# Two-layer trunk with windowed attention, causal convolution and gated delta-rule mixers

A Trainium2 kernel in Tile, and a series of changes to it. Each change is traced through the code, then its result is given.

The kernel transposes x into channel-major form. For each of two layers it projects it through `w_in` with weights and activations split into F32R high and low parts, so each product is three `PE.matmul` calls accumulated in PSUM. Mixers c (delta rule) and a (attention) run inline, while mixer b (a 31-tap convolution with layer norm and a pointwise product) is a generator that `bg.pump` advances between weight granules and `bg.drain()` finishes. The gated mixer outputs are multiplied by `w_out` and added to the residual kept in `xscr`. SBUF tiles come from tags with fixed slot counts, such as nine "big", four "bt" and three "mid". Tile orders the engines by the accesses to each tile and hands a slot on after the last access of its holder.

## The inputs

The reference program's inputs, by name, type and shape:

~~~text
x: float32 [1, 256, 2048]
positions: int32 [1, 256]
norm_w: float32 [2, 2048]
w_in: float32 [2, 2048, 6668]
q_norm_w: float32 [2, 64]
k_norm_w: float32 [2, 64]
sinks: float32 [2, 12]
b_conv_w: float32 [2, 31, 512]
b_conv_b: float32 [2, 512]
b_ln_w: float32 [2, 512]
b_ln_b: float32 [2, 512]
b_pw_w: float32 [2, 512, 512]
b_pw_b: float32 [2, 512]
c_conv_w: float32 [2, 4, 2304]
c_a_log: float32 [2, 6]
c_dt_bias: float32 [2, 6]
c_onorm_w: float32 [2, 128]
w_out: float32 [2, 2048, 2048]
~~~

## The kernel

This version passes the check below.

~~~python
import math
from contextlib import ExitStack
import concourse.bass as bass
import concourse.tile as tile
from concourse import mybir
from concourse._compat import with_exitstack
F32 = mybir.dt.float32
F32R = mybir.dt.float32r
I32 = mybir.dt.int32
AF = mybir.ActivationFunctionType
ALU = mybir.AluOpType
AX = mybir.AxisListType
PSUM = bass.MemoryType.PSUM
DRAM = bass.MemoryType.DRAM
P = 128
T = 256
D = 2048
KT = D // P
DEPTH = 2
EPS = 1e-6
HA, HKV, DA = 12, 4, 64
HC, DC = 6, 128
BT = 4
KB = 31
KC = 4
QA0, KA0, VA0, ZA0 = 0, 768, 1024, 1280
UB0, ZB0 = 2048, 3072
QC0, KC0, VC0 = 3584, 4352, 5120
BA0, ZC0 = 5888, 5900
NEG = -1.0e30
MAGIC = 12582912.0
TWO_PI = 2.0 * math.pi
CW1 = 6.28125
CW2 = 0.0019350051879882812
CW3 = TWO_PI - CW1 - CW2
PI_LOW = 3.1415925
INV_FREQ = [500000.0 ** (-(2.0 * j) / 16.0) for j in range(8)]
class Background:
    def __init__(self):
        self.chain, self.fill = [], []
    def pump(self, budget):
        for tasks in (self.chain, self.fill):
            while budget > 0 and tasks:
                try:
                    budget -= next(tasks[0])
                except StopIteration:
                    tasks.pop(0)
    def run_chain(self):
        while self.chain:
            for _ in self.chain.pop(0):
                pass
    def drain(self):
        self.pump(1e30)
@with_exitstack
def hybrid_trunk(ctx: ExitStack, tc: tile.TileContext, x, positions, norm_w, w_in, q_norm_w,
                 k_norm_w, sinks, b_conv_w, b_conv_b, b_ln_w, b_ln_b, b_pw_w, b_pw_b, c_conv_w,
                 c_a_log, c_dt_bias, c_onorm_w, w_out, out, dbg=None):
    nc = tc.nc
    V, S, G, PE = nc.vector, nc.scalar, nc.gpsimd, nc.tensor
    const = ctx.enter_context(tc.tile_pool(name="const", bufs=1))
    wp = ctx.enter_context(tc.tile_pool(name="wp", bufs=4))
    xp = ctx.enter_context(tc.tile_pool(name="xp", bufs=1))
    mp = ctx.enter_context(tc.tile_pool(name="mp", bufs=1))
    cp = ctx.enter_context(tc.tile_pool(name="cp", bufs=2))
    dp = ctx.enter_context(tc.tile_pool(name="dp", bufs=1, space=DRAM))
    pacc = ctx.enter_context(tc.tile_pool(name="pacc", bufs=3, space=PSUM))
    pmx = ctx.enter_context(tc.tile_pool(name="pmx", bufs=5, space=PSUM))
    uid = [0]
    def nm(s):
        uid[0] += 1
        return f"{s}_{uid[0]}"
    def big(shape, s, dt=F32):
        return mp.tile(shape, dt, tag="big", bufs=NBIG, name=nm(s))
    def mid(shape, s, dt=F32):
        return mp.tile(shape, dt, tag="mid", bufs=NMID, name=nm(s))
    def bt_(shape, s, dt=F32):
        return mp.tile(shape, dt, tag="bt", bufs=NB, name=nm(s))
    def prj(shape, s, dt=F32):
        return mp.tile(shape, dt, tag=s, bufs=2, name=nm(s))
    def sml(shape, s, dt=F32):
        return mp.tile(shape, dt, tag="sml", bufs=NSML, name=nm(s))
    def cmp_(shape, s, dt=F32):
        return cp.tile(shape, dt, tag=s, bufs=2, name=nm(s))
    def bank(shape, s):
        return pmx.tile(shape, F32, tag="mx", name=nm(s))
    NBIG, NB, NMID, NSML, WB = 9, 4, 3, 8, 3
    def show(name, ap):
        if dbg is not None and name in dbg:
            nc.sync.dma_start(dbg[name], ap)
    ident = const.tile([P, P], F32, name="ident")
    G.memset(ident, 0.0)
    G.affine_select(out=ident, in_=ident, pattern=[[-1, P]], compare_op=ALU.not_equal, fill=1.0,
                    base=0, channel_multiplier=1)
    ones = const.tile([P, P], F32, name="ones")
    G.memset(ones, 1.0)
    onesr = const.tile([P, P], F32R, name="onesr")
    V.tensor_copy(onesr, ones)
    ucum = const.tile([P, P], F32, name="ucum")
    G.affine_select(out=ucum, in_=ones, pattern=[[1, P]], compare_op=ALU.is_ge, fill=0.0, base=0,
                    channel_multiplier=-1)
    lstr = const.tile([P, P], F32R, name="lstr")
    tmpc = prj([P, P], "ca")
    G.affine_select(out=tmpc, in_=ones, pattern=[[-1, P]], compare_op=ALU.is_gt, fill=0.0, base=0,
                    channel_multiplier=1)
    V.tensor_copy(lstr, tmpc)
    mask16 = const.tile([P, 4, 2, 16], F32, name="mask16")
    G.memset(mask16, 0.0)
    G.memset(mask16[:, :, 1, :], 1.0)
    G.affine_select(out=mask16, in_=mask16, pattern=[[-32, 4], [0, 2], [0, 16]],
                    compare_op=ALU.is_ge, fill=0.0, base=0, channel_multiplier=1)
    G.affine_select(out=mask16, in_=mask16, pattern=[[32, 4], [0, 2], [0, 16]],
                    compare_op=ALU.is_ge, fill=0.0, base=15, channel_multiplier=-1)
    amask = const.tile([P, 2, P], F32, name="amask")
    G.memset(amask, 0.0)
    G.affine_select(out=amask[:, 0, :], in_=amask[:, 0, :], pattern=[[1, P]],
                    compare_op=ALU.is_gt, fill=NEG, base=0, channel_multiplier=-1)
    G.affine_select(out=amask[:, 1, :], in_=amask[:, 1, :], pattern=[[-1, P]],
                    compare_op=ALU.is_ge, fill=NEG, base=0, channel_multiplier=1)
    mean_b = const.tile([P, P], F32, name="mean_b")
    G.memset(mean_b, 1.0 / 512.0)
    expo = const.tile([P, 2, 64], F32, name="expo")
    G.memset(expo[:, 0, :], -0.5)
    G.memset(expo[:, 1, :], 0.5)
    def power(dst, src, half, n):
        e = expo[:, half, :n]
        if len(src.shape) == 3:
            e = e.rearrange("p (a b) -> p a b", a=src.shape[1])
        G.tensor_tensor(dst, src, e, ALU.pow)
    prow = const.tile([66, P], F32, name="prow")
    for r0, a, r in ((0, norm_w, 32), (32, b_conv_b, 8), (40, b_ln_w, 8), (48, b_ln_b, 8),
                     (56, b_pw_b, 8), (64, c_onorm_w, 2)):
        S.dma_start(prow[r0:r0 + r, :], a.rearrange("l (k p) -> (l k) p", p=P))
    brow = mid([DEPTH * KB, 512], "brow")
    S.dma_start(brow, b_conv_w.rearrange("l k c -> (l k) c"))
    crow = [big([DEPTH * KC, 9 * P], "crow") for _ in range(2)]
    for i in range(2):
        S.dma_start(crow[i], c_conv_w.rearrange("l k c -> (l k) c")[:, 9 * P * i:9 * P * (i + 1)])
    qkw = const.tile([P, 2, DEPTH, DA], F32, name="qkw")
    S.dma_start(qkw[:, 0], q_norm_w.partition_broadcast(P))
    S.dma_start(qkw[:, 1], k_norm_w.partition_broadcast(P))
    snk = const.tile([P, DEPTH, HA], F32, name="snk")
    S.dma_start(snk, sinks.partition_broadcast(P))
    alog = const.tile([P, DEPTH, HC], F32, name="alog")
    S.dma_start(alog, c_a_log.partition_broadcast(P))
    dtb = const.tile([P, DEPTH, HC], F32, name="dtb")
    S.dma_start(dtb, c_dt_bias.partition_broadcast(P))
    posi = const.tile([P, 2], I32, name="posi")
    S.dma_start(posi, positions.rearrange("o (t p) -> p (o t)", p=P), allow_slow_non_contiguous=True)
    prm = const.tile([P, 66], F32, name="prm")
    cbt = const.tile([P, BT, DEPTH * KB], F32, name="cbt")
    cct = const.tile([P, 18, DEPTH * KC], F32, name="cct")
    def small_params():
        pt = bank([P, 512], "pt")
        PE.transpose(pt[:, :66], prow[:66, :], ident[:66, :66])
        V.tensor_copy(prm, pt[:, :66])
        pt = bank([P, BT, DEPTH * KB], "pt")
        for i in range(BT):
            PE.transpose(pt[:, i, :], brow[:, i * P:(i + 1) * P], ident[:62, :62])
        V.tensor_copy(cbt, pt)
        pt = bank([P, 18, DEPTH * KC], "pt")
        for i in range(18):
            PE.transpose(pt[:, i, :], crow[i // 9][:, (i % 9) * P:(i % 9 + 1) * P], ident[:8, :8])
        V.tensor_copy(cct, pt)
        V.tensor_scalar(prm[:, 40:56], prm[:, 40:56], 0.5, None, ALU.mult)
        V.tensor_scalar(qkw[:, 0], qkw[:, 0], DA ** -0.5, None, ALU.mult)
        S.activation(alog, alog, AF.Exp)
    cs = const.tile([P, 2, 2, 8], F32, name="cs")
    def rope_tables():
        posf = cmp_([P, 2], "posf")
        V.tensor_copy(posf, posi)
        invf = cmp_([P, 8], "invf")
        for j in range(8):
            G.memset(invf[:, j:j + 1], INV_FREQ[j])
        ang = cmp_([P, 2, 8], "ang")
        V.tensor_tensor(ang, posf.unsqueeze(2).to_broadcast([P, 2, 8]),
                        invf.unsqueeze(1).to_broadcast([P, 2, 8]), ALU.mult)
        for which, shift in ((0, math.pi / 2), (1, 0.0)):
            n = cmp_([P, 2, 8], "rn")
            r = cmp_([P, 2, 8], "rr")
            V.tensor_scalar(n, ang, 1.0 / TWO_PI, shift / TWO_PI, ALU.mult, ALU.add)
            V.tensor_scalar(n, n, MAGIC, None, ALU.add)
            V.tensor_scalar(n, n, MAGIC, None, ALU.subtract)
            V.scalar_tensor_tensor(r, n, -CW1, ang, ALU.mult, ALU.add)
            V.scalar_tensor_tensor(r, n, -CW2, r, ALU.mult, ALU.add)
            V.scalar_tensor_tensor(r, n, -CW3, r, ALU.mult, ALU.add)
            if shift:
                V.tensor_scalar(r, r, shift, None, ALU.add)
            V.tensor_scalar(r, r, PI_LOW, -PI_LOW, ALU.min, ALU.max)
            S.activation(cs[:, which], r, AF.Sin)
    def stage(parts, n):
        st = wp.tile([P, 8 * 268], F32, tag="st", bufs=3, name=nm("st"))
        v = st[:, :8 * n].rearrange("p (k c) -> p k c", k=8)
        for c0, src in parts:
            nc.sync.dma_start(v[:, :, c0:c0 + src.shape[2]], src)
        return v
    def split(v):
        k, n = v.shape[1], v.shape[2]
        hi = wp.tile([P, 4 * 268], F32R, tag="wh", bufs=WB, name=nm("wh"))
        lo = wp.tile([P, 4 * 268], F32R, tag="wl", bufs=WB, name=nm("wl"))
        hi = hi[:, :k * n].rearrange("p (k c) -> p k c", k=k)
        lo = lo[:, :k * n].rearrange("p (k c) -> p k c", k=k)
        S.activation(hi, v, AF.Copy)
        V.tensor_tensor(lo, v, hi.bitcast(F32), ALU.subtract)
        return hi, lo
    bg = Background()
    BUD = {"ub": 1.2, "va": 1.3, "c": 0.5, "a": 1.2, "g": 1.2, "out": 1.3}
    ACT_TAPS = 3
    IMM = True
    def mm3(acc, wh, wl, ah, al, first, last):
        PE.matmul(acc, wh, ah, start=first, stop=False, skip_group_check=True)
        PE.matmul(acc, wh, al, start=False, stop=False, skip_group_check=True)
        PE.matmul(acc, wl, ah, start=False, stop=last, skip_group_check=True)
    def granules(parts_of):
        for s in range(2):
            v, = [stage(*parts_of(s))]
            for g in range(2):
                yield 8 * s + 4 * g, split(v[:, 4 * g:4 * g + 4, :])
    def channel_block(src, col, act, kind):
        acc = pacc.tile([P, 2, T], F32, tag="acc", name=nm("acc"))
        w = src.rearrange("(k p) c -> p k c", p=P)
        for k0, (hi, lo) in granules(
                lambda s: ([(0, w[:, 8 * s:8 * s + 8, col:col + 256])], 256)):
            for c in range(2):
                cc = slice(c * P, (c + 1) * P)
                for k in range(4):
                    ah, al = act(k0 + k)
                    mm3(acc[:, c, :], hi[:, k, cc], lo[:, k, cc], ah, al,
                        k0 + k == 0 and c == 0, k0 + k == KT - 1)
            bg.pump(BUD[kind])
        return acc
    def token_block(src, cols, act, kind):
        n = sum(b for _, b in cols)
        accs = [pacc.tile([P, 512], F32, tag="acc", name=nm("acc")) for _ in range(2)]
        w = src.rearrange("(k p) c -> p k c", p=P)
        if n <= 268:
            def parts(s):
                r, c0 = [], 0
                for a, b in cols:
                    r.append((c0, w[:, 8 * s:8 * s + 8, a:a + b]))
                    c0 += b
                return r, n
            gr = granules(parts)
            step = 4
        else:
            col = cols[0][0]
            def gen():
                for s in range(4):
                    st = wp.tile([P, 8 * 268], F32, tag="st", bufs=3, name=nm("st"))
                    v = st[:, :2048].rearrange("p (k c) -> p k c", k=4)
                    nc.sync.dma_start(v, w[:, 4 * s:4 * s + 4, col:col + 512])
                    for g in range(2):
                        yield 4 * s + 2 * g, split(v[:, 2 * g:2 * g + 2, :])
            gr = gen()
            step = 2
        for k0, (hi, lo) in gr:
            for k in range(step):
                ah, al = act(k0 + k)
                for tb in range(2):
                    ts = slice(tb * P, (tb + 1) * P)
                    acc = accs[tb][:, :n]
                    f, e = k0 + k == 0, k0 + k == KT - 1
                    PE.matmul(acc, ah[:, ts], hi[:, k, :], start=f, stop=False)
                    PE.matmul(acc, ah[:, ts], lo[:, k, :], start=False, stop=False)
                    PE.matmul(acc, al[:, ts], hi[:, k, :], start=False, stop=e)
            bg.pump(BUD[kind])
        return accs
    xscr = dp.tile([KT // 2, P, 2 * T], F32, name="xscr")
    xh, xl, ssq = {}, {}, {}
    def set_x(l, i, xt):
        nc.sync.dma_start(xscr[i], xt.rearrange("p a t -> p (a t)"))
        for c in range(2):
            k = 2 * i + c
            nw = prm[:, l * KT + k:l * KT + k + 1]
            h = xp.tile([P, T], F32R, tag=f"xh{k}", name=nm("xh"))
            lo = xp.tile([P, T], F32R, tag=f"xl{k}", name=nm("xl"))
            S.activation(h, xt[:, c, :], AF.Copy, scale=nw)
            V.scalar_tensor_tensor(lo, xt[:, c, :], nw, h.bitcast(F32), ALU.mult, ALU.subtract)
            xh[k], xl[k] = h, lo
        sq = mid([P, 2, T], "sq")
        S.activation(sq, xt, AF.Square)
        if i == 0:
            acc = cp.tile([P, 2, T], F32, tag="ssq", bufs=1, name=nm("ssq"))
            ssq[l] = acc
            G.tensor_copy(acc, sq)
        else:
            G.tensor_tensor(ssq[l], ssq[l], sq, ALU.add)
    def row_of(col, f, name):
        dg = mid([P, 2, P], "dg")
        for tb in range(2):
            V.tensor_scalar(dg[:, tb, :], ident, col[:, tb:tb + 1], f, ALU.mult, ALU.mult)
        ps = bank([P, T], "rowp")
        PE.matmul(ps, ones, dg.rearrange("p a t -> p (a t)"), start=True, stop=True)
        r = cp.tile([P, T], F32, tag=name, bufs=1, name=nm(name)) if name == "hrow" else \
            mid([P, T], name)
        V.tensor_copy(r, ps)
        return r
    def norm_scale(l):
        ps = bank([P, 2], "ssp")
        for tb in range(2):
            for c in range(2):
                PE.matmul(ps[:, tb:tb + 1], ssq[l][:, c, tb * P:(tb + 1) * P], ones[:, 0:1],
                          start=(c == 0), stop=(c == 1))
        m = cmp_([P, 2], "msq")
        V.tensor_scalar(m, ps, 1.0 / D, EPS, ALU.mult, ALU.add)
        rstd = cmp_([P, 2], "rstd")
        power(rstd, m, 0, 2)
        return rstd, row_of(rstd, 0.5, "hrow")
    def bc2(row):
        return row.unsqueeze(1).to_broadcast([P, 2, T])
    def half_silu(dst, hx):
        th = prj([P, 2, T], "th")
        S.activation(th, hx, AF.Tanh)
        V.scalar_tensor_tensor(dst, th, 1.0, hx, ALU.add, ALU.mult)
    def layer(l):
        win, wout = w_in[l], w_out[l]
        act = lambda k: (xh[k], xl[k])
        scale = {}
        def get_scale():
            if not scale:
                scale["rstd"], scale["hrow"] = norm_scale(l)
            return scale["rstd"], scale["hrow"]
        def proj(col, kind, z=None):
            acc = channel_block(win, col, act, kind)
            _, hrow = get_scale()
            if z is None:
                z = prj([P, 2, T], "z")
            V.tensor_tensor(z, acc, bc2(hrow), ALU.mult)
            return z
        res = {}
        bh = bt_([P, BT, T], "bh")
        for i in range(2):
            proj(UB0 + 256 * i, "ub", bh[:, 2 * i:2 * i + 2, :])
        for i in range(2):
            g = proj(UB0 + 512 + 256 * i, "ub")
            th = prj([P, 2, T], "th")
            S.activation(th, g, AF.Tanh)
            bi = bh[:, 2 * i:2 * i + 2, :]
            V.scalar_tensor_tensor(bi, th, 1.0, bi, ALU.add, ALU.mult)
        show(f"bh{l}", bh)
        bg.fill.append(mixer_b(l, bh, res))
        accs = token_block(win, [(VA0, 256), (BA0, 12)], act, "va")
        rstd, hrow = get_scale()
        va = mp.tile([P, 2, HKV, DA], F32, tag="va", bufs=1, name=nm("va"))
        ba = cmp_([P, 2, 2 * HC], "ba")
        for tb in range(2):
            S.activation(va[:, tb].rearrange("p h d -> p (h d)"), accs[tb][:, :256], AF.Copy,
                         scale=rstd[:, tb:tb + 1])
            S.activation(ba[:, tb, :], accs[tb][:, 256:268], AF.Copy, scale=rstd[:, tb:tb + 1])
        beta2, g = c_scalars(l, ba)
        show(f"g{l}", g)
        kT = big([P, HC, T], "ckT")
        ssk = cmp_([P, 2, HC], "ssk")
        ssqq = cmp_([P, 2, HC], "ssqq")
        def conv(ct, z, dst):
            ca = prj([P, 2, T], "ca")
            for c in range(2):
                w = cct[:, ct + c, l * KC:(l + 1) * KC]
                S.activation(ca[:, c, :], z[:, c, :], AF.Copy, scale=w[:, 3:4])
                for s in range(1, 4):
                    V.scalar_tensor_tensor(ca[:, c, s:], z[:, c, :T - s], w[:, 3 - s:4 - s],
                                           ca[:, c, s:], ALU.mult, ALU.add)
            half_silu(dst, ca)
        def sums(src, dst, h0):
            ps = bank([P, 2, 2, DC], "tsum")
            for c in range(2):
                for tb in range(2):
                    PE.transpose(ps[:, c, tb, :], src[:, h0 + c, tb * P:(tb + 1) * P], ident)
            for c in range(2):
                for tb in range(2):
                    junk = cmp_([P, DC], "junk")
                    S.activation(junk, ps[:, c, tb, :], AF.Square,
                                 accum_out=dst[:, tb, h0 + c:h0 + c + 1])
        def qk_block(blk):
            accs = token_block(win, [(512 * blk, 512)], act, "a")
            for tb in range(2):
                r = rstd[:, tb:tb + 1]
                if blk == 0:
                    S.activation(qs[:, tb, 0:8, :].rearrange("p h d -> p (h d)"), accs[tb],
                                 AF.Copy, scale=r)
                else:
                    S.activation(qs[:, tb, 8:12, :].rearrange("p h d -> p (h d)"),
                                 accs[tb][:, :256], AF.Copy, scale=r)
                    S.activation(ks[:, tb].rearrange("p h d -> p (h d)"), accs[tb][:, 256:],
                                 AF.Copy, scale=r)
                sq = mid([P, 8, DA], "asq")
                S.activation(sq.rearrange("p h d -> p (h d)"), accs[tb], AF.Square, scale=r)
                V.tensor_reduce(ssa[:, tb, 8 * blk:8 * blk + 8], sq, AX.X, ALU.add)
        for i in range(3):
            z = proj(KC0 + 256 * i, "c")
            conv(6 + 2 * i, z, kT[:, 2 * i:2 * i + 2, :])
            sums(kT, ssk, 2 * i)
        sk = cmp_([P, 2, HC], "sk")
        V.tensor_scalar(sk, ssk, EPS, None, ALU.add)
        nk = cmp_([P, 2, HC], "nk")
        power(nk, sk, 1, 2 * HC)
        tj = cmp_([P, 2, HC], "tj")
        V.reciprocal(tj, sk)
        V.scalar_tensor_tensor(tj, tj, 0.5, beta2, ALU.mult, ALU.mult)
        qT = big([P, HC, T], "cqT")
        for i in range(3):
            z = proj(QC0 + 256 * i, "c")
            conv(2 * i, z, qT[:, 2 * i:2 * i + 2, :])
            sums(qT, ssqq, 2 * i)
        vr = big([P, 2, HC, DC], "cvr")
        for i in range(3):
            z = proj(VC0 + 256 * i, "c")
            vt = mid([P, 2, T], "vt")
            conv(12 + 2 * i, z, vt)
            ps = bank([P, 2, 2, DC], "vtp")
            for c in range(2):
                for tb in range(2):
                    PE.transpose(ps[:, c, tb, :], vt[:, c, tb * P:(tb + 1) * P], ident)
            V.tensor_tensor(
                vr[:, :, 2 * i:2 * i + 2, :].rearrange("p t h d -> p h t d"), ps,
                nk[:, :, 2 * i:2 * i + 2].rearrange("p t h -> p h t").unsqueeze(3)
                .to_broadcast([P, 2, 2, DC]), ALU.mult)
        show(f"kT{l}", kT)
        show(f"qT{l}", qT)
        show(f"vr{l}", vr)
        for _ in mixer_c(l, qT, kT, vr, tj, g, ssqq, res):
            pass
        qs = big([P, 2, HA, DA], "aqs")
        ks = mid([P, 2, HKV, DA], "aks")
        ssa = cmp_([P, 2, HA + HKV], "ssa")
        for blk in range(2):
            qk_block(blk)
        for _ in mixer_a(l, qs, ks, va, ssa, res):
            pass
        y = {}
        for key, n, col, k0 in (("c", 6, ZC0, 10), ("a", 6, ZA0, 0), ("b", 4, ZB0, 6)):
            new = bt_ if key == "b" else big
            if key == "b":
                bg.drain()
            yh = new([P, n, T], "yh" + key, F32R)
            yl = new([P, n, T], "yl" + key, F32R)
            for i in range(n // 2):
                z = proj(col + 256 * i, "g")
                half_silu(z, z)
                cc = slice(2 * i, 2 * i + 2)
                V.tensor_tensor(z, z, res[key][:, cc, :], ALU.mult)
                S.activation(yh[:, cc, :], z, AF.Copy)
                V.tensor_tensor(yl[:, cc, :], z, yh[:, cc, :].bitcast(F32), ALU.subtract)
                for c in range(2):
                    y[k0 + 2 * i + c] = (yh[:, 2 * i + c, :], yl[:, 2 * i + c, :])
        for i in range(KT // 2):
            xt = xp.tile([P, 2, T], F32, tag="xt", bufs=3, name=nm("xt"))
            nc.scalar.dma_start(xt.rearrange("p a t -> p (a t)"), xscr[i])
            acc = channel_block(wout, 256 * i, lambda k: y[k], "out")
            V.tensor_tensor(xt, xt, acc, ALU.add)
            if l + 1 < DEPTH:
                set_x(l + 1, i, xt)
            else:
                ps = bank([P, 2, 2, P], "otp")
                for tb in range(2):
                    for c in range(2):
                        PE.transpose(ps[:, tb, c, :], xt[:, c, tb * P:(tb + 1) * P], ident)
                ot = mid([P, 2, 256], "ot")
                S.activation(ot, ps.rearrange("p t c q -> p t (c q)"), AF.Copy)
                nc.sync.dma_start(
                    out[0].rearrange("(t p) c -> p t c", p=P)[:, :, 256 * i:256 * i + 256], ot)
    def mixer_b(l, h, res):
        acc = bt_([P, BT, T], "bacc")
        for k in range(KB - 1, -1, -1):
            s = KB - 1 - k
            on_act = s % ACT_TAPS == 1
            if on_act:
                pr = bt_([P, BT, T], "bpr")
            for i in range(BT):
                w = cbt[:, i, l * KB + k:l * KB + k + 1]
                if s == 0:
                    S.activation(acc[:, i, :], h[:, i, :], AF.Identity, scale=w,
                                 bias=prm[:, 32 + l * BT + i:33 + l * BT + i])
                elif on_act:
                    S.activation(pr[:, i, s:], h[:, i, :T - s], AF.Copy, scale=w)
                else:
                    V.scalar_tensor_tensor(acc[:, i, s:], h[:, i, :T - s], w, acc[:, i, s:],
                                           ALU.mult, ALU.add)
                    yield 0.38
            if on_act:
                V.tensor_tensor(acc[:, :, s:], acc[:, :, s:], pr[:, :, s:], ALU.add)
                yield 1.1
        show(f"bconv{l}", acc)
        s2 = mid([P, 2, T], "s2")
        V.tensor_tensor(s2, acc[:, 0:2, :], acc[:, 2:4, :], ALU.add)
        mu = bank([P, T], "mu")
        for c in range(2):
            PE.matmul(mu, mean_b, s2[:, c, :], start=(c == 0), stop=(c == 1))
        V.tensor_tensor(acc, acc, mu.unsqueeze(1).to_broadcast([P, BT, T]), ALU.subtract)
        yield 1.8
        sq = bt_([P, BT, T], "bsq")
        S.activation(sq, acc, AF.Square)
        V.tensor_tensor(sq[:, 0:2, :], sq[:, 0:2, :], sq[:, 2:4, :], ALU.add)
        ps = bank([P, 2], "bss")
        for tb in range(2):
            for c in range(2):
                PE.matmul(ps[:, tb:tb + 1], sq[:, c, tb * P:(tb + 1) * P], mean_b[:, 0:1],
                          start=(c == 0), stop=(c == 1))
        m = cmp_([P, 2], "bvar")
        V.tensor_scalar(m, ps, EPS, None, ALU.add)
        r = cmp_([P, 2], "brs")
        power(r, m, 0, 2)
        row = row_of(r, 1.0, "brow")
        yield 1.5
        V.tensor_tensor(acc, acc, row.unsqueeze(1).to_broadcast([P, BT, T]), ALU.mult)
        yield 1.1
        sh = bt_([P, BT, T], "bsh", F32R)
        sl = bt_([P, BT, T], "bsl", F32R)
        for i in range(BT):
            c = l * BT + i
            S.activation(acc[:, i, :], acc[:, i, :], AF.Identity, bias=prm[:, 48 + c:49 + c],
                         scale=prm[:, 40 + c:41 + c])
        for i in range(2):
            cc = slice(2 * i, 2 * i + 2)
            half_silu(acc[:, cc, :], acc[:, cc, :])
            S.activation(sh[:, cc, :], acc[:, cc, :], AF.Copy)
            V.tensor_tensor(sl[:, cc, :], acc[:, cc, :], sh[:, cc, :].bitcast(F32), ALU.subtract)
            yield 1.5
        w = b_pw_w[l].rearrange("(k p) c -> p k c", p=P)
        o = bt_([P, BT, T], "ob")
        for half in range(2):
            st = wp.tile([P, 8 * 268], F32, tag="st", bufs=3, name=nm("st"))
            v = st[:, :1024].rearrange("p (k c) -> p k c", k=4)
            nc.sync.dma_start(v, w[:, :, 256 * half:256 * half + 256])
            wh, wl = split(v)
            ps = bank([P, 2, T], "pwp")
            for c in range(2):
                for k in range(4):
                    cc = slice(c * P, (c + 1) * P)
                    mm3(ps[:, c, :], wh[:, k, cc], wl[:, k, cc], sh[:, k, :], sl[:, k, :],
                        c == 0 and k == 0, k == 3)
            for c in range(2):
                i = 2 * half + c
                S.activation(o[:, i, :], ps[:, c, :], AF.Identity,
                             bias=prm[:, 56 + l * BT + i:57 + l * BT + i])
            yield 1.5
        show(f"ob{l}", o)
        res["b"] = o
    def c_scalars(l, ba):
        beta2 = cmp_([P, 2, HC], "beta2")
        S.activation(beta2, ba[:, :, 0:HC], AF.Tanh, scale=0.5)
        V.tensor_scalar(beta2, beta2, 1.0, None, ALU.add)
        xa = cmp_([P, 2, HC], "xa")
        V.tensor_tensor(xa, ba[:, :, HC:], dtb[:, l].unsqueeze(1).to_broadcast([P, 2, HC]),
                        ALU.add)
        na = cmp_([P, 2, HC], "na")
        V.scalar_tensor_tensor(na, xa, -1.0, xa, ALU.mult, ALU.min)
        u = cmp_([P, 2, HC], "ua")
        S.activation(u, na, AF.Exp)
        yv = cmp_([P, 2, HC], "ya")
        V.tensor_scalar(yv, u, 1.0, None, ALU.add)
        ln = cmp_([P, 2, HC], "lna")
        S.activation(ln, yv, AF.Ln)
        e = cmp_([P, 2, HC], "ea")
        V.tensor_scalar(e, yv, 1.0, None, ALU.subtract)
        V.tensor_tensor(e, u, e, ALU.subtract)
        ry = cmp_([P, 2, HC], "rya")
        V.reciprocal(ry, yv)
        V.tensor_tensor(e, e, ry, ALU.mult)
        V.tensor_tensor(ln, ln, e, ALU.add)
        V.scalar_tensor_tensor(ln, xa, 0.0, ln, ALU.max, ALU.add)
        g = cmp_([P, 2, HC], "ga")
        V.scalar_tensor_tensor(g, ln, -1.0, alog[:, l].unsqueeze(1).to_broadcast([P, 2, HC]),
                               ALU.mult, ALU.mult)
        return beta2, g
    def mixer_c(l, qT, kT, vr, tj, g, ssq_, res):
        gh = cmp_([P, 2, HC], "gh", F32R)
        V.tensor_copy(gh, g)
        gl = cmp_([P, 2, HC], "gl", F32R)
        V.tensor_tensor(gl, g, gh.bitcast(F32), ALU.subtract)
        e0 = big([P, HC, T], "e0")
        k1 = big([P, HC, 2, P], "k1")
        e1 = k1[:, :, 0, :]
        tail = cmp_([P, HC], "tail")
        tp = bank([P, HC], "tailp")
        PE.matmul(tp, lstr, gh[:, 0, :], start=True, stop=False)
        PE.matmul(tp, lstr, gl[:, 0, :], start=False, stop=True)
        V.tensor_copy(tail, tp)
        for tb in range(2):
            gu = big([P, 2, HC, P], "gu", F32R)
            for i, gg in enumerate((gh, gl)):
                G.tensor_tensor(gu[:, i], gg[:, tb].bitcast(F32).unsqueeze(2).to_broadcast([P, HC, P]),
                                ucum.unsqueeze(1).to_broadcast([P, HC, P]), ALU.mult)
            for hh in range(2):
                hs = slice(3 * hh, 3 * hh + 3)
                ps = bank([P, 3, P], "dec")
                for i in range(2):
                    PE.matmul(ps.rearrange("p h t -> p (h t)"), lstr,
                              gu[:, i, hs, :].rearrange("p h t -> p (h t)"), start=(i == 0),
                              stop=(i == 1))
                S.activation(e0[:, hs, 0:P] if tb == 0 else e1[:, hs, :], ps, AF.Exp)
                if tb == 1:
                    ps = bank([P, 3, P], "dec")
                    for i in range(2):
                        PE.matmul(ps.rearrange("p h t -> p (h t)"), onesr,
                                  gu[:, i, hs, :].rearrange("p h t -> p (h t)"), start=(i == 0),
                                  stop=(i == 1))
                    for h in range(3):
                        S.activation(e0[:, 3 * hh + h, P:], ps[:, h, :], AF.Exp,
                                     bias=tail[:, 3 * hh + h:3 * hh + h + 1])
                yield 0.2
        for tb, e in ((0, e0[:, :, 0:P]), (1, e1)):
            G.affine_select(out=e, in_=e, pattern=[[0, HC], [1, P]], compare_op=ALU.is_ge,
                            fill=0.0, base=0, channel_multiplier=-1)
        G.tensor_tensor(e0, e0, tj[:, 0, :].unsqueeze(2).to_broadcast([P, HC, T]), ALU.mult)
        G.tensor_tensor(e1, e1, tj[:, 1, :].unsqueeze(2).to_broadcast([P, HC, P]), ALU.mult)
        show(f"e0{l}", e0)
        yield 0.2
        kk0 = e0
        kq0 = big([P, HC, T], "kq0")
        for h in range(HC):
            ps = bank([P, 2, T], "gram")
            PE.matmul(ps[:, 0, :], kT[:, h, 0:P], kT[:, h, :], start=True, stop=True)
            PE.matmul(ps[:, 1, :], kT[:, h, 0:P], qT[:, h, :], start=True, stop=True)
            V.tensor_tensor(kq0[:, h, :], ps[:, 1, :], e0[:, h, :], ALU.mult)
            V.tensor_tensor(kk0[:, h, :], ps[:, 0, :], e0[:, h, :], ALU.mult)
            yield 0.7
        for h0 in range(0, HC, 2):
            ps = bank([P, 2, 2, P], "gram")
            for h in range(2):
                PE.matmul(ps[:, h, 0, :], kT[:, h0 + h, P:], kT[:, h0 + h, P:], start=True, stop=True)
                PE.matmul(ps[:, h, 1, :], kT[:, h0 + h, P:], qT[:, h0 + h, P:], start=True, stop=True)
            for w in (1, 0):
                V.tensor_tensor(k1[:, h0:h0 + 2, w, :], ps[:, :, w, :], e1[:, h0:h0 + 2, :], ALU.mult)
            yield 0.7
        show(f"kk0{l}", kk0)
        yd = (kk0[:, :, 0:P], k1[:, :, 0, :])
        scr = dp.tile([8, 2, HC, 16, 16], F32, tag="scr", bufs=1, name=nm("scr"))
        for b in range(8):
            for tb in range(2):
                bs = slice(16 * b, 16 * b + 16)
                nc.sync.dma_start(scr[b, tb].rearrange("h j i -> j h i"), yd[tb][bs, :, bs])
        yb = sml([96, 16, 16], "yb")
        nc.sync.dma_start(yb.rearrange("p j i -> p (j i)"),
                          scr.rearrange("b t h j i -> (b t h) (j i)"))
        mt = big([P, 2 * HC, P], "mt")
        G.memset(mt, 0.0)
        m16 = sml([P, 2 * HC, 32], "m16")
        G.memset(m16, 0.0)
        bt = big([P, 2 * HC, P], "bt")
        mk = mask16.rearrange("p a b c -> p (a b c)").unsqueeze(1).to_broadcast([P, HC, P])
        for tb in range(2):
            G.tensor_tensor(bt[:, tb * HC:(tb + 1) * HC, :], yd[tb], mk, ALU.mult)
        mb = sml([96, 16, 16], "mb")
        V.memset(mb, 0.0)
        V.memset(mb.rearrange("p j i -> p (j i)")[:, 0:256:17], 1.0)
        yield 0.3
        tmp = sml([96, 256], "tmp")
        for i in range(1, 16):
            t = tmp[:, :i * i].rearrange("p (c j) -> p c j", c=i)
            V.tensor_tensor(t, mb[:, :i, :i].rearrange("p j c -> p c j"),
                            yb[:, :i, i].unsqueeze(1).to_broadcast([96, i, i]), ALU.mult)
            V.tensor_reduce(mb[:, i, :i], t, AX.X, ALU.add, negate=True)
            yield 0.3
        mbt = sml([96, 16, 16], "mbt")
        V.tensor_copy(mbt, mb.rearrange("p j c -> p c j"))
        scr2 = dp.tile([2, 8, 2 * HC, 16, 16], F32, tag="scr2", bufs=1, name=nm("scr2"))
        for i, m in enumerate((mb, mbt)):
            nc.sync.dma_start(scr2[i].rearrange("b u j c -> (b u) (j c)"),
                              m.rearrange("p j c -> p (j c)"))
        for b in range(8):
            bs = slice(16 * b, 16 * b + 16)
            nc.sync.dma_start(m16[bs, :, 16 * (b % 2):16 * (b % 2) + 16],
                              scr2[0, b].rearrange("u j c -> j u c"))
            nc.sync.dma_start(mt[bs, :, bs], scr2[1, b].rearrange("u j c -> j u c"))
        yield 0.3
        pp = bank([P, 2 * HC, 32], "p16")
        for u in range(2 * HC):
            PE.matmul(pp[:, u, :], bt[:, u, :], m16[:, u, :], start=True, stop=True)
        p16 = sml([P, 2 * HC, 32], "p16s")
        S.activation(p16, pp, AF.Copy)
        up = bank([P, 2 * HC, 32], "u16")
        for u in range(2 * HC):
            PE.matmul(up[:, u, :], mt[:, u, :], p16[:, u, :], start=True, stop=True)
        m32 = sml([P, 2 * HC, 32], "m32")
        V.tensor_tensor(m32, m16, up, ALU.subtract)
        yield 1.0
        for q in range(4):
            qs_ = slice(32 * q, 32 * q + 32)
            V.transpose(mt[qs_, :, qs_], m32[qs_])
        yield 1.8
        def yt(u, rows, cols):
            return yd[u // HC][rows, u % HC, cols]
        un = sml([P, 2 * HC, 32], "un")
        p32 = sml([P, 2 * HC, 32], "p32")
        ab = [(slice(64 * e, 64 * e + 32), slice(64 * e + 32, 64 * e + 64)) for e in range(2)]
        pps = [bank([P, 2 * HC, 32], "p32p") for _ in range(2)]
        for u in range(2 * HC):
            for (a, b), pp in zip(ab, pps):
                PE.matmul(pp[b, u, :], yt(u, a, b), m32[a, u, :], start=True, stop=True)
        for (a, b), pp in zip(ab, pps):
            S.activation(p32[b], pp[b], AF.Copy)
        ups = [bank([P, 2 * HC, 32], "u32p") for _ in range(2)]
        for u in range(2 * HC):
            for (a, b), up in zip(ab, ups):
                PE.matmul(up[b, u, :], mt[b, u, b], p32[b, u, :], start=True, stop=True)
        for (a, b), up in zip(ab, ups):
            S.activation(un[b], up[b], AF.Copy, scale=-1.0)
            V.transpose(mt[a, :, b], un[b])
            yield 0.5
        mp64 = big([P, 2, 2 * HC, 64], "mp64")
        m64, p64 = mp64[0:64, 0], mp64[:, 1]
        G.memset(m64, 0.0)
        S.activation(m64[0:32, :, 0:32], m32[0:32], AF.Copy)
        S.activation(m64[32:64, :, 32:64], m32[32:64], AF.Copy)
        S.activation(m64[32:64, :, 0:32], un[32:64], AF.Copy)
        lo, hi = slice(0, 64), slice(64, 128)
        for g_ in range(2):
            us = slice(g_ * HC, (g_ + 1) * HC)
            pp = bank([P, HC, 64], "p64p")
            for u in range(HC):
                PE.matmul(pp[hi, u, :], yt(g_ * HC + u, lo, hi), m64[:, g_ * HC + u, :],
                          start=True, stop=True)
            S.activation(p64[hi, us, :], pp[hi], AF.Copy)
            up = bank([P, HC, 64], "u64p")
            for u in range(HC):
                PE.matmul(up[lo, u, :], p64[hi, g_ * HC + u, :], mt[hi, g_ * HC + u, hi],
                          start=True, stop=True)
            S.activation(mt[lo, us, hi], up[lo], AF.Copy, scale=-1.0)
            yield 0.3
        show(f"mt{l}", mt)
        z = big([P, 2, HC, DC], "cz")
        sco = cmp_([P, 2, HC], "sco")
        rq = cmp_([P, 2, HC], "rq")
        V.tensor_scalar(rq, ssq_, EPS, None, ALU.add)
        power(rq, rq, 0, 2 * HC)
        V.tensor_scalar(rq, rq, DC ** -0.5, None, ALU.mult)
        os_ = vr
        sso = cmp_([P, 2, HC], "sso")
        for tb in range(2):
            for hh in range(2):
                hs = slice(3 * hh, 3 * hh + 3)
                if tb:
                    ps = bank([P, 3, DC], "cr")
                    for h in range(3):
                        PE.matmul(ps[:, h, :], kk0[:, 3 * hh + h, P:], z[:, 0, 3 * hh + h, :],
                                  start=True, stop=True)
                    V.tensor_tensor(vr[:, 1, hs, :], vr[:, 1, hs, :], ps, ALU.subtract)
                ps = bank([P, 3, DC], "cz")
                for h in range(3):
                    PE.matmul(ps[:, h, :], mt[:, tb * HC + 3 * hh + h, :],
                              vr[:, tb, 3 * hh + h, :], start=True, stop=True)
                S.activation(z[:, tb, hs, :], ps, AF.Copy)
                yield 0.5
            for hh in range(2):
                hs = slice(3 * hh, 3 * hh + 3)
                ps = bank([P, 3, DC], "co")
                for h in range(3):
                    hd = 3 * hh + h
                    if tb == 0:
                        PE.matmul(ps[:, h, :], kq0[:, hd, 0:P], z[:, 0, hd, :], start=True, stop=True)
                    else:
                        PE.matmul(ps[:, h, :], kq0[:, hd, P:], z[:, 0, hd, :], start=True, stop=False)
                        PE.matmul(ps[:, h, :], k1[:, hd, 1, :], z[:, 1, hd, :], start=False, stop=True)
                for h in range(3):
                    junk = cmp_([P, DC], "junk")
                    S.activation(junk, ps[:, h, :], AF.Square,
                                 accum_out=sso[:, tb, 3 * hh + h:3 * hh + h + 1])
                S.activation(os_[:, tb, hs, :], ps, AF.Copy)
                yield 0.5
            rqt = rq[:, tb, :]
            w = cmp_([P, HC], "wro")
            V.tensor_tensor(w, rqt, rqt, ALU.mult)
            V.tensor_tensor(w, w, sso[:, tb, :], ALU.mult)
            V.tensor_scalar(w, w, 1.0 / DC, EPS, ALU.mult, ALU.add)
            power(w, w, 0, HC)
            V.tensor_tensor(sco[:, tb, :], w, rqt, ALU.mult)
            V.tensor_tensor(os_[:, tb], os_[:, tb],
                            sco[:, tb, :].unsqueeze(2).to_broadcast([P, HC, DC]), ALU.mult)
            yield 1.2
        o = big([P, HC, T], "oc")
        for h0 in range(0, HC, 2):
            ps = bank([P, 2, T], "cot")
            for h in range(2):
                for tb in range(2):
                    PE.transpose(ps[:, h, tb * P:(tb + 1) * P], os_[:, tb, h0 + h, :], ident)
            S.activation(o[:, h0:h0 + 2, :], ps, AF.Copy, scale=prm[:, 64 + l:65 + l])
            yield 0.2
        show(f"oc{l}", o)
        res["c"] = o
    def mixer_a(l, qs, ks, va, ssa, res):
        H = HA + HKV
        rr = cmp_([P, 2, H], "arr")
        V.tensor_scalar(rr, ssa, 1.0 / DA, EPS, ALU.mult, ALU.add)
        power(rr, rr, 0, 2 * H)
        for tb in range(2):
            V.tensor_tensor(qs[:, tb], qs[:, tb],
                            rr[:, tb, :HA].unsqueeze(2).to_broadcast([P, HA, DA]), ALU.mult)
            V.tensor_tensor(ks[:, tb], ks[:, tb],
                            rr[:, tb, HA:].unsqueeze(2).to_broadcast([P, HKV, DA]), ALU.mult)
            G.tensor_tensor(qs[:, tb], qs[:, tb],
                            qkw[:, 0, l].unsqueeze(1).to_broadcast([P, HA, DA]), ALU.mult)
            G.tensor_tensor(ks[:, tb], ks[:, tb],
                            qkw[:, 1, l].unsqueeze(1).to_broadcast([P, HKV, DA]), ALU.mult)
            yield 1.2
        for a, n in ((qs, HA), (ks, HKV)):
            x1, x2 = a[:, :, :, 0:8], a[:, :, :, 8:16]
            cb = cs[:, 0].unsqueeze(2).to_broadcast([P, 2, n, 8])
            sb = cs[:, 1].unsqueeze(2).to_broadcast([P, 2, n, 8])
            t = mid([P, 2, n, 8], "rt1")
            t2 = mid([P, 2, n, 8], "rt2")
            G.tensor_tensor(t, x2, sb, ALU.mult)
            G.tensor_tensor(t2, x1, sb, ALU.mult)
            G.tensor_tensor(x1, x1, cb, ALU.mult)
            G.tensor_tensor(x2, x2, cb, ALU.mult)
            G.tensor_tensor(x1, x1, t, ALU.subtract)
            G.tensor_tensor(x2, x2, t2, ALU.add)
        show(f"qs{l}", qs)
        qT = big([P, HA // 2, T], "aqT")
        kT = big([P, HKV, T], "akT")
        for src, n in ((ks, HKV // 2), (qs, HA // 2)):
            v = src.rearrange("p t h d -> p t (h d)")
            for i0 in range(0, n, 2):
                ps = bank([P, 2, T], "qkt")
                for i in range(2):
                    for tb in range(2):
                        PE.transpose(ps[:, i, tb * P:(tb + 1) * P],
                                     v[:, tb, (i0 + i) * P:(i0 + i + 1) * P], ident)
                if src is qs:
                    S.activation(qT[:, i0:i0 + 2, :], ps, AF.Copy)
                else:
                    for r in range(2):
                        for r2 in range(2):
                            S.activation(kT[64 * r2:64 * r2 + 64, r:HKV:2, :],
                                         ps[64 * r:64 * r + 64], AF.Copy)
                yield 0.2
        mx = cmp_([P, HA, 2], "amx")
        nm_ = cmp_([P, HA, 2], "anm")
        den = cmp_([P, HA, 2], "aden")
        ex = cmp_([P, HA, 2], "aex")
        am = amask.rearrange("p a b -> p (a b)")
        o = big([P, HA // 2, T], "oa")
        for pr in range(HA // 2):
            s2 = []
            for r in range(2):
                h = 2 * pr + r
                kv = h // 3
                rs = slice(64 * r, 64 * r + 64)
                ps = bank([P, 384], "sc")
                PE.matmul(ps[:, 0:P], qT[rs, pr, 0:P], kT[rs, kv, 0:P], start=True, stop=True)
                PE.matmul(ps[:, P:], qT[rs, pr, P:], kT[rs, kv, :], start=True, stop=True)
                s = sml([P, 384], "sm")
                sk = snk[:, l, h:h + 1]
                V.tensor_tensor_reduce(s[:, 0:P], ps[:, 0:P], amask[:, 1, :], 1.0, sk, ALU.add,
                                       ALU.max, mx[:, h, 0:1])
                V.tensor_tensor_reduce(s[:, P:], ps[:, P:], am, 1.0, sk, ALU.add, ALU.max,
                                       mx[:, h, 1:2])
                s2.append(s)
                yield 0.8
            hs = slice(2 * pr, 2 * pr + 2)
            V.tensor_scalar(nm_[:, hs, :], mx[:, hs, :], -1.0, None, ALU.mult)
            V.tensor_tensor(ex[:, hs, :], nm_[:, hs, :],
                            snk[:, l, hs].unsqueeze(2).to_broadcast([P, 2, 2]), ALU.add)
            S.activation(ex[:, hs, :], ex[:, hs, :], AF.Exp)
            for r in range(2):
                h = 2 * pr + r
                for b, seg in ((0, slice(0, P)), (1, slice(P, 384))):
                    S.activation(s2[r][:, seg], s2[r][:, seg], AF.Exp, bias=nm_[:, h, b:b + 1],
                                 accum_out=den[:, h, b:b + 1])
            V.tensor_tensor(den[:, hs, :], den[:, hs, :], ex[:, hs, :], ALU.add)
            V.reciprocal(den[:, hs, :], den[:, hs, :])
            op = bank([P, T], "ov")
            for r in range(2):
                h = 2 * pr + r
                kv = h // 3
                s = s2[r]
                for b, seg in ((0, slice(0, P)), (1, slice(P, 384))):
                    S.activation(s[:, seg], s[:, seg], AF.Copy, scale=den[:, h, b:b + 1])
                ps = bank([P, 3, P], "ptp")
                for j in range(3):
                    PE.transpose(ps[:, j, :], s[:, j * P:(j + 1) * P], ident)
                pt = sml([P, 3, P], "pts")
                S.activation(pt, ps, AF.Copy)
                rs = slice(64 * r, 64 * r + 64)
                PE.matmul(op[rs, 0:P], va[:, 0, kv, :], pt[:, 0, :], start=True, stop=True)
                PE.matmul(op[rs, P:], va[:, 0, kv, :], pt[:, 1, :], start=True, stop=False)
                PE.matmul(op[rs, P:], va[:, 1, kv, :], pt[:, 2, :], start=False, stop=True)
                yield 0.8
            S.activation(o[:, pr, :], op, AF.Copy)
        show(f"oa{l}", o)
        res["a"] = o
    small_params()
    rope_tables()
    xv = x[0].rearrange("(t p) c -> p t c", p=P)
    for j in range(4):
        xc = big([P, 2, 512], "xc")
        nc.sync.dma_start(xc, xv[:, :, 512 * j:512 * j + 512])
        for c0 in range(2):
            ps = bank([P, 2, T], "xtp")
            for c in range(2):
                for tb in range(2):
                    q = (2 * c0 + c) * P
                    PE.transpose(ps[:, c, tb * P:(tb + 1) * P], xc[:, tb, q:q + P], ident)
            xt = big([P, 2, T], "xt0")
            V.tensor_copy(xt, ps)
            set_x(0, 2 * j + c0, xt)
    for l in range(DEPTH):
        layer(l)
_INS = ['x', 'positions', 'norm_w', 'w_in', 'q_norm_w', 'k_norm_w', 'sinks', 'b_conv_w', 'b_conv_b',
        'b_ln_w', 'b_ln_b', 'b_pw_w', 'b_pw_b', 'c_conv_w', 'c_a_log', 'c_dt_bias', 'c_onorm_w',
        'w_out']
_OUTS = [((1, T, D), 'float32')]
def kernel(**inputs):
    import numpy as _np
    import concourse.bacc as _bacc
    import concourse.tile as _tile
    from concourse import mybir as _mybir
    from concourse.bass_utils import run_bass_kernel_spmd as _run
    nc = _bacc.Bacc("TRN2", target_bir_lowering=False, num_devices=1)
    arrays, args = {}, []
    for name in _INS:
        a = _np.ascontiguousarray(inputs[name])
        arrays[f"in_{name}_dram"] = a
        args.append(nc.dram_tensor(f"in_{name}_dram", a.shape, _mybir.dt.from_np(a.dtype), kind="ExternalInput").ap())
    for i, (shape, dtype) in enumerate(_OUTS):
        dt = _mybir.dt.from_np(_np.dtype(dtype))
        args.append(nc.dram_tensor(f"out_{i}_dram", shape, dt, kind="ExternalOutput").ap())
    with _tile.TileContext(nc) as tc:
        hybrid_trunk(tc, *args)
    r = _run(nc, [arrays], core_ids=[0])
    got = tuple(r.results[0][f"out_{i}_dram"] for i in range(len(_OUTS)))
    return got[0]
~~~

## The check

Each version is built for the chip and then run in the instruction-level simulator with its race detector on. The run must end, and the outputs must be finite and agree with the reference within bounds. A version can fail by a data race (a PSUM bank conflict among them), a semaphore race, a deadlock, NaN or inf, wrong values, a read of memory that it has not written, or a refusal by the build. The simulator fills memory that was never written with NaN and refuses most reads of bytes that still belong to an earlier tile. Tile gives a tile its slot at its first write; tiles of one tag take their slots in the order in which the code first writes them, while other ready work may be reordered; a deadlock over slots is found when the kernel is built.

## Change 1, to the kernel above

~~~diff
--- before.py
+++ after.py
@@ -99,7 +99,7 @@
     G.affine_select(out=ucum, in_=ones, pattern=[[1, P]], compare_op=ALU.is_ge, fill=0.0, base=0,
                     channel_multiplier=-1)
     lstr = const.tile([P, P], F32R, name="lstr")
-    tmpc = prj([P, P], "ca")
+    tmpc = const.tile([P, P], F32, name="tmpc")
     G.affine_select(out=tmpc, in_=ones, pattern=[[-1, P]], compare_op=ALU.is_gt, fill=0.0, base=0,
                     channel_multiplier=1)
     V.tensor_copy(lstr, tmpc)
@@ -195,8 +195,8 @@
         return v
     def split(v):
         k, n = v.shape[1], v.shape[2]
-        hi = wp.tile([P, 4 * 268], F32R, tag="wh", bufs=WB, name=nm("wh"))
-        lo = wp.tile([P, 4 * 268], F32R, tag="wl", bufs=WB, name=nm("wl"))
+        hi = wp.tile([P, 4 * 268], F32R, tag="wh", bufs=4, name=nm("wh"))
+        lo = wp.tile([P, 4 * 268], F32R, tag="wl", bufs=4, name=nm("wl"))
         hi = hi[:, :k * n].rearrange("p (k c) -> p k c", k=k)
         lo = lo[:, :k * n].rearrange("p (k c) -> p k c", k=k)
         S.activation(hi, v, AF.Copy)
@@ -205,7 +205,6 @@
     bg = Background()
     BUD = {"ub": 1.2, "va": 1.3, "c": 0.5, "a": 1.2, "g": 1.2, "out": 1.3}
     ACT_TAPS = 3
-    IMM = True
     def mm3(acc, wh, wl, ah, al, first, last):
         PE.matmul(acc, wh, ah, start=first, stop=False, skip_group_check=True)
         PE.matmul(acc, wh, al, start=False, stop=False, skip_group_check=True)
~~~

The change gives `tmpc` its own tile in the `const` pool instead of a slot of the "ca" tag, raises the `wh` and `wl` tags from three buffers to four, and deletes the constant `IMM`. Two things are to be checked: whether all SBUF pools together still fit in a partition with the larger `wp` and `const`, and whether no remaining line depends on `IMM` or on `tmpc` taking a "ca" slot.

The SBUF pools open in the order `const`, `wp`, `xp`, `mp`, `cp`. With tiles rounded up to 32 bytes, `const` holds 8896 bytes plus 512 for `tmpc`, 9408. In `wp`, `st` takes 3 × 8576, and `wh` and `wl` take 4 × 4288 each: 60032. `xp` has 32 tiles of 1024 bytes and three of 2048: 38912. `mp` has "big" 9 × 6144, "bt" 4 × 4096, "sml" 8 × 1536, "mid" 3 × 2048, 12288 for "ca", "z" and "th", and 2048 for `va`: 104448.

These sum to 212800 bytes. The Trainium skill, "SBUF — State Buffer", gives about 208 KiB usable, 212992 bytes. Under 200 bytes remain for `cp`, whose `ssq` tile alone needs 2048.

Taking `tmpc` out of "ca" returns nothing, because `ca = prj([P, 2, T], "ca")` still sets two slots of 2048 bytes. `lstr` is copied from `tmpc` in either place, and `IMM = True` binds only a Python bool, so the second place is harmless. The build cannot place `cp`.

Verdict: the build refuses it.

Result: the version was refused by the build.

~~~text
ValueError: Not enough space for pool "cp" with 8.6875 kb per partition, max_allocated=0 in MemoryType.SB. There was 0.03125 kb per partition left
  Pool allocated at kernel.py:64
  line 917, in kernel: hybrid_trunk(tc, *args)
~~~

## Change 2, to the kernel above

~~~diff
--- before.py
+++ after.py
@@ -807,21 +807,17 @@
         show(f"qs{l}", qs)
         qT = big([P, HA // 2, T], "aqT")
         kT = big([P, HKV, T], "akT")
-        for src, n in ((ks, HKV // 2), (qs, HA // 2)):
-            v = src.rearrange("p t h d -> p t (h d)")
+        for src, dst, n in ((qs, qT, HA // 2), (ks, kT, HKV)):
             for i0 in range(0, n, 2):
                 ps = bank([P, 2, T], "qkt")
                 for i in range(2):
                     for tb in range(2):
-                        PE.transpose(ps[:, i, tb * P:(tb + 1) * P],
-                                     v[:, tb, (i0 + i) * P:(i0 + i + 1) * P], ident)
-                if src is qs:
-                    S.activation(qT[:, i0:i0 + 2, :], ps, AF.Copy)
-                else:
-                    for r in range(2):
-                        for r2 in range(2):
-                            S.activation(kT[64 * r2:64 * r2 + 64, r:HKV:2, :],
-                                         ps[64 * r:64 * r + 64], AF.Copy)
+                        if src is qs:
+                            v = qs[:, tb, 2 * (i0 + i):2 * (i0 + i) + 2, :]
+                        else:
+                            v = ks[:, tb, i0 + i, :].unsqueeze(1).to_broadcast([P, 2, DA])
+                        PE.transpose(ps[:, i, tb * P:(tb + 1) * P], v, ident)
+                S.activation(dst[:, i0:i0 + 2, :], ps, AF.Copy)
                 yield 0.2
         mx = cmp_([P, HA, 2], "amx")
         nm_ = cmp_([P, HA, 2], "anm")
~~~

The change transposes queries before keys, feeds each key head to `PE.transpose` as a view repeated twice, and evacuates each bank with one copy into `dst`. Two things are to be checked: whether `PE.transpose` accepts the three-dimensional views, including the step-0 one, as 128 columns, and whether both 64-partition halves of `kT[:, kv, :]` hold the key head that the score matmuls read.

`PE.transpose` is a matmul: the Trainium skill, "TensorE: Matmul & The Clock Gate", gives it as `in.T @ identity`, so `v` is the stationary operand. That operand is a [K, M] matrix whose columns follow one step along the partition. The loop takes `qs` first. Its view `qs[:, tb, 2 * (i0 + i):2 * (i0 + i) + 2, :]` has counts 2 and 64 at steps 64 and 1, which merge into one run of 128.

The `ks` pass then builds `ks[:, tb, i0 + i, :].unsqueeze(1).to_broadcast([P, 2, DA])`, with counts 2 and 64 at steps 0 and 1. To merge, the outer step would have to be 64; it is 0, so two free dims remain and no single column step describes them.

For the second place, `n` is `HKV`, so `i0` takes 0 and 2 and covers all four heads. The repeated columns name each head for partitions 0-63 and again for 64-127, as `kT[rs, kv, 0:P]` expects. That layout is right, but the first key transpose is refused while the kernel is built.

Verdict: the build refuses it.

Result: the version was refused by the build.

~~~text
AssertionError: matmul: the stationary operand (lhsT) lowers to [[512, 128], [0, 2], [1, 64]], which must be a [K, M] pattern with exactly one free dimension (got 3 dims including the partition dim); slice or rearrange lhsT so its free dims merge (the compiler back end: "RHS AP can only have one free dimension")
  line 914, in kernel: hybrid_trunk(tc, *args)
  line 893, in hybrid_trunk: layer(l)
  line 427, in layer: for _ in mixer_a(l, qs, ks, va, ssa, res):
  line 819, in mixer_a: PE.transpose(ps[:, i, tb * P:(tb + 1) * P], v, ident)
~~~

## Change 3, to the kernel above

~~~diff
--- before.py
+++ after.py
@@ -464,7 +464,7 @@
             s = KB - 1 - k
             on_act = s % ACT_TAPS == 1
             if on_act:
-                pr = bt_([P, BT, T], "bpr")
+                pr = big([P, BT, T], "bpr")
             for i in range(BT):
                 w = cbt[:, i, l * KB + k:l * KB + k + 1]
                 if s == 0:
@@ -487,7 +487,7 @@
             PE.matmul(mu, mean_b, s2[:, c, :], start=(c == 0), stop=(c == 1))
         V.tensor_tensor(acc, acc, mu.unsqueeze(1).to_broadcast([P, BT, T]), ALU.subtract)
         yield 1.8
-        sq = bt_([P, BT, T], "bsq")
+        sq = big([P, BT, T], "bsq")
         S.activation(sq, acc, AF.Square)
         V.tensor_tensor(sq[:, 0:2, :], sq[:, 0:2, :], sq[:, 2:4, :], ALU.add)
         ps = bank([P, 2], "bss")
@@ -503,8 +503,8 @@
         yield 1.5
         V.tensor_tensor(acc, acc, row.unsqueeze(1).to_broadcast([P, BT, T]), ALU.mult)
         yield 1.1
-        sh = bt_([P, BT, T], "bsh", F32R)
-        sl = bt_([P, BT, T], "bsl", F32R)
+        sh = big([P, BT, T], "bsh", F32R)
+        sl = big([P, BT, T], "bsl", F32R)
         for i in range(BT):
             c = l * BT + i
             S.activation(acc[:, i, :], acc[:, i, :], AF.Identity, bias=prm[:, 48 + c:49 + c],
~~~

The change moves the `mixer_b` temporaries `bpr`, `bsq`, `bsh` and `bsl` from the "bt" tag to the "big" tag. Two things are to be checked: whether every "big" tile, in first-write order, can get one of the nine slots wherever `bg.pump` interleaves `mixer_b`, and whether `bsh` and `bsl` can get slots at `bg.drain()` beside the `yh` and `yl` tiles of mixers c and a.

`bpr` is written by four `S.activation` calls and last read by `V.tensor_tensor(acc[:, :, s:], acc[:, :, s:], pr[:, :, s:], ALU.add)`, with no `yield` between. `bsq` ends in the `bss` matmuls, also before the next `yield`. Each adds one tile only inside a pump. `bsh` and `bsl` cross yields, so two "big" slots can stay held while other code runs.

`mixer_c` is driven by a plain `for` without pumps. Its peak is six: `kT`, `qT`, `vr`, `gu`, `e0`, `k1`, and later `vr`, `e0`, `k1`, `kq0`, `mt`, `bt`. Two held tiles make eight. The projections ahead of the gating hold at most three, and `mixer_a` holds four with `oc`. First writes of a tag follow code order, so each finds one of nine slots free once the lines before it have run.

At `bg.drain()` the gating loops have read `oc` and `oa` for the last time. Four `yh` and `yl` tiles remain, and `bsh` and `bsl` make six. Inside the "a" gating, `oa` would make seven. The moved tiles are 4096 bytes in 6144-byte slots, so no pool grows.

Verdict: it passes the check.

Result: the version passed the check.

## Change 4, to the kernel above

~~~diff
--- before.py
+++ after.py
@@ -516,7 +516,7 @@
             V.tensor_tensor(sl[:, cc, :], acc[:, cc, :], sh[:, cc, :].bitcast(F32), ALU.subtract)
             yield 1.5
         w = b_pw_w[l].rearrange("(k p) c -> p k c", p=P)
-        o = bt_([P, BT, T], "ob")
+        o = big([P, BT, T], "ob")
         for half in range(2):
             st = wp.tile([P, 8 * 268], F32, tag="st", bufs=3, name=nm("st"))
             v = st[:, :1024].rearrange("p (k c) -> p k c", k=4)
@@ -568,8 +568,7 @@
         gl = cmp_([P, 2, HC], "gl", F32R)
         V.tensor_tensor(gl, g, gh.bitcast(F32), ALU.subtract)
         e0 = big([P, HC, T], "e0")
-        k1 = big([P, HC, 2, P], "k1")
-        e1 = k1[:, :, 0, :]
+        e1 = big([P, HC, P], "e1")
         tail = cmp_([P, HC], "tail")
         tp = bank([P, HC], "tailp")
         PE.matmul(tp, lstr, gh[:, 0, :], start=True, stop=False)
@@ -605,8 +604,9 @@
         G.tensor_tensor(e1, e1, tj[:, 1, :].unsqueeze(2).to_broadcast([P, HC, P]), ALU.mult)
         show(f"e0{l}", e0)
         yield 0.2
-        kk0 = e0
+        kk0 = big([P, HC, T], "kk0")
         kq0 = big([P, HC, T], "kq0")
+        k1 = big([P, HC, 2, P], "k1")
         for h in range(HC):
             ps = bank([P, 2, T], "gram")
             PE.matmul(ps[:, 0, :], kT[:, h, 0:P], kT[:, h, :], start=True, stop=True)
~~~

The change moves `ob` to the "big" tag and gives `e1`, `kk0` and `k1` separate "big" tiles where `e1` was a view of `k1` and `kk0` an alias of `e0`. Two things are to be checked: whether nine "big" slots cover every tile live at once in `mixer_c` with `ob` possibly held, and whether `yd` and later matmuls read only written parts of `kk0` and `k1`.

In the decay loop `kT`, `qT`, `vr`, `gu`, `e0` and `e1` are live, six "big" tiles. `gu` is last read by the `onesr` matmuls, before the gram loops. There `kq0` and `kk0` join `kT`, `qT`, `vr`, `e0`, `e1`: seven. `e0` is last read at `h` = 5, before `k1` is first written in the second loop, so `k1` makes seven again. After that loop `kT`, `qT` and `e1` are finished; `vr`, `kk0`, `kq0`, `k1`, `mt`, `bt` are six, and `mp64`, then `cz`, each come after their predecessor's last read. A held `ob` makes eight. In the gating, `oa`, four `yh` and `yl` tiles and `ob` are six. Nine slots cover every point.

The first loop writes `kk0[:, h, :]` for six heads over all 256 columns. The second writes `k1[:, h0:h0 + 2, w, :]` for `h0` 0, 2, 4 and both `w`, which fills `k1`. `yd` is formed after both loops, and the later reads `kk0[:, 3 * hh + h, P:]` and `k1[:, hd, 1, :]` lie inside these writes. `e1` is filled by two head triples at `tb == 1`, and it stays unchanged through both products.

Verdict: it passes the check.

Result: the version passed the check.

## Change 5, on top of change 4

~~~diff
--- before.py
+++ after.py
@@ -308,7 +308,7 @@
     def bc2(row):
         return row.unsqueeze(1).to_broadcast([P, 2, T])
     def half_silu(dst, hx):
-        th = prj([P, 2, T], "th")
+        th = mid([P, 2, T], "th")
         S.activation(th, hx, AF.Tanh)
         V.scalar_tensor_tensor(dst, th, 1.0, hx, ALU.add, ALU.mult)
     def layer(l):
@@ -319,23 +319,21 @@
             if not scale:
                 scale["rstd"], scale["hrow"] = norm_scale(l)
             return scale["rstd"], scale["hrow"]
-        def proj(col, kind, z=None):
+        def proj(col, kind):
             acc = channel_block(win, col, act, kind)
             _, hrow = get_scale()
-            if z is None:
-                z = prj([P, 2, T], "z")
+            z = mid([P, 2, T], "z")
             V.tensor_tensor(z, acc, bc2(hrow), ALU.mult)
             return z
         res = {}
-        bh = bt_([P, BT, T], "bh")
-        for i in range(2):
-            proj(UB0 + 256 * i, "ub", bh[:, 2 * i:2 * i + 2, :])
+        bh = big([P, BT, T], "bh")
+        halves = [proj(UB0 + 256 * i, "ub") for i in range(2)]
         for i in range(2):
             g = proj(UB0 + 512 + 256 * i, "ub")
-            th = prj([P, 2, T], "th")
+            th = mid([P, 2, T], "th")
             S.activation(th, g, AF.Tanh)
-            bi = bh[:, 2 * i:2 * i + 2, :]
-            V.scalar_tensor_tensor(bi, th, 1.0, bi, ALU.add, ALU.mult)
+            V.scalar_tensor_tensor(bh[:, 2 * i:2 * i + 2, :], th, 1.0, halves[i], ALU.add,
+                                   ALU.mult)
         show(f"bh{l}", bh)
         bg.fill.append(mixer_b(l, bh, res))
         accs = token_block(win, [(VA0, 256), (BA0, 12)], act, "va")
@@ -611,16 +609,16 @@
             ps = bank([P, 2, T], "gram")
             PE.matmul(ps[:, 0, :], kT[:, h, 0:P], kT[:, h, :], start=True, stop=True)
             PE.matmul(ps[:, 1, :], kT[:, h, 0:P], qT[:, h, :], start=True, stop=True)
+            V.tensor_tensor(kk0[:, h, :], ps[:, 0, :], e0[:, h, :], ALU.mult)
             V.tensor_tensor(kq0[:, h, :], ps[:, 1, :], e0[:, h, :], ALU.mult)
-            V.tensor_tensor(kk0[:, h, :], ps[:, 0, :], e0[:, h, :], ALU.mult)
             yield 0.7
         for h0 in range(0, HC, 2):
             ps = bank([P, 2, 2, P], "gram")
             for h in range(2):
                 PE.matmul(ps[:, h, 0, :], kT[:, h0 + h, P:], kT[:, h0 + h, P:], start=True, stop=True)
                 PE.matmul(ps[:, h, 1, :], kT[:, h0 + h, P:], qT[:, h0 + h, P:], start=True, stop=True)
-            for w in (1, 0):
-                V.tensor_tensor(k1[:, h0:h0 + 2, w, :], ps[:, :, w, :], e1[:, h0:h0 + 2, :], ALU.mult)
+            V.tensor_tensor(k1[:, h0:h0 + 2], ps,
+                            e1[:, h0:h0 + 2, :].unsqueeze(2).to_broadcast([P, 2, 2, P]), ALU.mult)
             yield 0.7
         show(f"kk0{l}", kk0)
         yd = (kk0[:, :, 0:P], k1[:, :, 0, :])
@@ -804,6 +802,9 @@
             G.tensor_tensor(x2, x2, cb, ALU.mult)
             G.tensor_tensor(x1, x1, t, ALU.subtract)
             G.tensor_tensor(x2, x2, t2, ALU.add)
+        kd = big([P, 2, HKV, 2, DA], "kd")
+        for tb in range(2):
+            S.activation(kd[:, tb], ks[:, tb].unsqueeze(2).to_broadcast([P, HKV, 2, DA]), AF.Copy)
         show(f"qs{l}", qs)
         qT = big([P, HA // 2, T], "aqT")
         kT = big([P, HKV, T], "akT")
~~~

The change moves `z` and `th` to the "mid" tag and `bh` to "big", keeps two projections in `halves`, merges the `k1` products, reorders the `kk0` product and adds `kd`. Two things are to be checked: whether "big" has slots for `bh`, `ob` and `kd` beside the mixers' tiles, and whether three "mid" slots suffice for `halves`, `g` and `th` until their last reads.

`bh` is last read by the convolution taps of `mixer_b`, and `ob` is first written after them, so at most one is live. With the tiles of the version it starts from, `mixer_c` peaks at seven: `kT`, `qT`, `vr`, `e1`, `kk0`, `kq0`, and `e0` or `k1`. One more makes eight. `kd` is written beside `oc`, `qs` and one of `bh` or `ob`, which is four. Nine "big" slots suffice.

"mid" has `NMID` = 3 slots. The list `halves` takes two: each is last read by `V.scalar_tensor_tensor` with `halves[i]`, in the loop that follows. There `g = proj(UB0 + 512 + 256 * i, "ub")` writes its `z` into the third. Next comes `th = mid([P, 2, T], "th")`, first written by `S.activation(th, g, AF.Tanh)`.

That activation needs a fourth slot. `g` is released only after the same activation reads it. `halves[0]` is released after the product that reads `th`, and `halves[1]` after the product at `i` = 1, later still. All three holders wait for `th`, and `th` waits for one of them: a deadlock in layer 0.

Verdict: it deadlocks.

Result: the version deadlocked.

~~~text
DeadlockException: Deadlock detected!
Tile xt_725_5025 (needed by I-5026, InstDMACopy from kernel.py::445) is waiting for a slot of tag 'xt' of pool 'xp' (bufs=3); all of that tag's slots are held by xt_673_4628, xt_691_4761, xt_708_4893.
Tile th_119_741 (needed by I-742, InstActivation from kernel.py::334) is waiting for a slot of tag 'mid' of pool 'mp' (bufs=3); all of that tag's slots are held by z_106_620, z_118_739, z_94_501.
Tile acc_202_1359 (needed by I-1366, InstMatmult from kernel.py::210) is waiting for a slot of tag 'acc' of pool 'pacc' (bufs=3); all of that tag's slots are held by acc_120_744, acc_162_1047, acc_182_1203.
Tile wh_211_1454 (needed by I-1456, InstActivation from kernel.py::202) is waiting for a slot of tag 'wh' of pool 'wp' (bufs=3); all of that tag's slots are held by wh_204_1362, wh_206_1392, wh_209_1424.
[cut]
~~~
